# A change to a kernel

A Trainium2 kernel in Tile. Each change is traced through the code before it is run; then its result is given, and at the end why.

## The inputs

From the reference program:

~~~python
D_MODEL = 1024
BATCH = 1
SEQ = 1024
DEPTH = 1
CHUNK = 64
D_MIX = D_MODEL
GLA_W = D_MIX // 2
GLA_HEADS = 4
GLA_DV = GLA_W // GLA_HEADS
GLA_DK = GLA_DV // 2
GLA_QK_W = GLA_HEADS * GLA_DK
GLA_GATE_RANK = 16
GLA_GATE_TAU = 16.0
HGRN_W = D_MIX // 4
HGRN_HEADS = 4
HGRN_DV = HGRN_W // HGRN_HEADS
HGRN_DK = 64
HGRN_QK_W = HGRN_HEADS * HGRN_DK
SB_W = D_MIX - GLA_W - HGRN_W
SB_HEADS = 4
SB_DH = SB_W // SB_HEADS
SB_BLOCK = 128
IN_WIDTHS = (GLA_QK_W, GLA_QK_W, GLA_W, GLA_GATE_RANK, GLA_W,
             HGRN_QK_W, HGRN_QK_W, HGRN_W, HGRN_W,
             SB_W, SB_W, SB_W, SB_W)
D_IN = sum(IN_WIDTHS)
EPS = 1e-6
ATT_HEADS = 8
ATT_KV_HEADS = 2
ATT_HEAD_DIM = 64
ATT_GROUP = ATT_HEADS // ATT_KV_HEADS
WINDOW = 128
BLOCK = 128
ML_HEADS = 4
ML_HEAD_DIM = 128
ML_CHUNK = 64
CONV_WIDTH = 4
MEM_LEN = 256
X_HEADS = 4
X_HEAD_DIM = 128
N_GROUPS = 4
EXPERTS_PER_GROUP = 8
N_EXPERTS = N_GROUPS * EXPERTS_PER_GROUP
TOP_K = 2
D_EXPERT = 512
MOE_BLOCK = 128
def setup_inputs(seed=0):
    out = dict(first_inputs(seed))
    for name, value in second_inputs(seed + 1).items():
        if name != "x":
            out[name + "_2"] = value
    return out
def setup_inputs(seed=0):
    import zlib
    import numpy as np
    out = dict(_drawn_inputs(seed))
    spreads = {}
    factors = {'b_gla_gate': 3.055,
     'conv_b_2': 7.19,
     'norm_att_out_2': 3.36,
     'norm_ml_out_2': 3.345,
     'norm_cross_2': 8.0,
     'norm_mem_2': 8.0,
     'b_router_group_2': 30.904,
     'b_router_expert_2': 40.912,
     'norm_final_2': 7.913,
     'norm_ffn_2': 8.0}
    for name, (base, spread) in spreads.items():
        noise = np.random.default_rng([zlib.crc32(name.encode()), seed]).standard_normal(out[name].shape)
        drawn = base * np.exp(spread * noise) if base else spread * noise
        out[name] = __import__('jax').numpy.asarray(drawn.astype(out[name].dtype))
    for name, factor in factors.items():
        out[name] = (out[name] * factor).astype(out[name].dtype)
    return out
~~~

## The kernel

This version passes the check below. Parts that the changes do not touch are left out, as marked.

~~~python
import math
from contextlib import ExitStack
import concourse.bass as bass
import concourse.tile as tile
from concourse import mybir
from concourse._compat import with_exitstack
from concourse.masks import make_identity
F32 = mybir.dt.float32
F32R = mybir.dt.float32r
I32 = mybir.dt.int32
U8 = mybir.dt.uint8
BF16 = mybir.dt.bfloat16
AF = mybir.ActivationFunctionType
ALU = mybir.AluOpType
AX = mybir.AxisListType
PSUM = bass.MemoryType.PSUM
EPS = 1e-6
S = 1024
D = 1024
HALF = 512
LEVELS = (64, 32, 16, 8, 4, 2)
@with_exitstack
# ... lines 23 to 29 left out
):
    nc = tc.nc
    pe, act, dve, pool, sp = nc.tensor, nc.scalar, nc.vector, nc.gpsimd, nc.sync
    def A(o, i, f, **kw):
        act.activation(out=o, in_=i, func=f, **kw)
    def TT(o, a, b, op, eng=None):
        (eng or dve).tensor_tensor(out=o, in0=a, in1=b, op=op)
    def TS(o, a, s1, op0, s2=None, op1=None, eng=None):
        if op1 is None:
            (eng or dve).tensor_scalar(out=o, in0=a, scalar1=s1, scalar2=None, op0=op0)
        else:
            (eng or dve).tensor_scalar(out=o, in0=a, scalar1=s1, scalar2=s2, op0=op0, op1=op1)
    def STT(o, a, s, b, op0, op1, **kw):
        dve.scalar_tensor_tensor(out=o, in0=a, scalar=s, in1=b, op0=op0, op1=op1, **kw)
    def show(name, ap, view=lambda d: d):
        if dbg is not None and name in dbg:
            sp.dma_start(out=view(dbg[name]), in_=ap)
    MUL, ADD, SUB, MAX, MIN, POW, DIV = (
        ALU.mult, ALU.add, ALU.subtract, ALU.max, ALU.min, ALU.pow, ALU.divide)
    act.preload_act_table_set("natural_log_exp_and_others")
    def mkpool(name, stack=None, bufs=1, **kw):
        return (stack or ctx).enter_context(tc.tile_pool(name=name, bufs=bufs, reuse_waits="tile", **kw))
# ... lines 52 to 54 left out
    def bank(tag, bufs):
        return ps[0].tile([128, 512], F32, name=tag, tag=tag, bufs=bufs)
    def mmb():
        return bank("mm", 2)
    def tpb():
        return bank("tp", 2)
    def atb():
        return bank("tp", 2)
    def atb2():
        return ps[0].tile([128, 2, 512], F32, name="at2", tag="at2", bufs=2)
    ident = const.tile([128, 128], F32, name="ident")
    make_identity(nc, ident)
    cols = const.tile([128, 128], F32, name="cols")
    ncol = [0]
    def col(n):
        a = cols[:, ncol[0]:ncol[0] + n]
        ncol[0] += n
        return a
    def vec_cols(v, n):
        a = col(n)
        sp.dma_start(out=a, in_=v.rearrange("(k p) -> p k", p=128))
        return a
    st = mkpool("st")
    front = ExitStack()
    wp = mkpool("wp", front)
    big = mkpool("big", front)
    nx = mkpool("nx", front)
    def split(hi, lo, src, scale=None):
        if scale is None:
            A(hi, src, AF.Copy)
            TT(lo, src, hi.bitcast(F32), SUB)
        else:
            A(hi, src, AF.Identity, scale=scale)
            STT(lo, src, scale, hi.bitcast(F32), MUL, SUB)
    def slab(parts, k, n):
        raw = wp.tile([128, 1024], F32, name="raw", tag="raw", bufs=2)
        rv = raw[:, 0:k * n].rearrange("p (k n) -> p k n", k=k)
        o = 0
        for part in parts:
            w = part.shape[-1]
            sp.dma_start(out=rv[:, :, o:o + w], in_=part)
            o += w
        hi = wp.tile([128, 1024], F32R, name="whi", tag="whi", bufs=2)
        lo = wp.tile([128, 1024], F32R, name="wlo", tag="wlo", bufs=2)
        with tc.high_priority():
            split(hi[:, 0:k * n], lo[:, 0:k * n], raw[:, 0:k * n])
        return (hi[:, 0:k * n].rearrange("p (k n) -> p k n", k=k),
                lo[:, 0:k * n].rearrange("p (k n) -> p k n", k=k))
    def kview(w):
        return w.rearrange("(k p) n -> p k n", p=128)
    def mm3(o, l, r, start, stop):
        pe.matmul(out=o, lhsT=l[0], rhs=r[0], start=start, stop=False)
        pe.matmul(out=o, lhsT=l[0], rhs=r[1], start=False, stop=False)
        pe.matmul(out=o, lhsT=l[1], rhs=r[0], start=False, stop=stop)
    def fslice(n=HALF):
        t = big.tile([128, 2, HALF], F32R, name="fs", tag="fs", bufs=NB)
        return t[:, 0, 0:n], t[:, 1, 0:n]
    NB = 13
    def proj_fm(hT, parts, n=128, k=8):
        w = slab(parts, k, n)
        o = mmb()
        for i in range(k):
            mm3(o[0:n, 0:hT[i][0].shape[-1]], (w[0][:, i], w[1][:, i]), hT[i], i == 0, i == k - 1)
        return o
    def proj_tm(hT, w, c0, done, kk=8, n=256):
        nt = hT[0][0].shape[-1] // 128
        step = 4
        ws = [slab([kview(w)[:, k0:k0 + step, c0:c0 + n]], step, n) for k0 in range(0, kk, step)]
        for j in range(nt // 2):
# ... lines 124 to 130 left out
            done(j, o)
    def transpose4(o, srcs):
        for j, s in enumerate(srcs):
            pe.transpose(o[0:s.shape[-1], j * 128:j * 128 + s.shape[0]], s, ident[0:s.shape[0], 0:s.shape[0]])
    ones = const.tile([128, 1], F32, name="ones")
    pool.memset(ones, 1.0)
    mhalf = const.tile([128, 8], F32, name="mhalf")
    pool.memset(mhalf, -0.5)
    def rsq(o, ms, n):
        TS(o, ms, EPS, ADD, eng=pool)
        TT(o, o, mhalf[0:o.shape[0], 0:n], POW, eng=pool)
    def rstd_of(xt, n, junk):
        ss = st.tile([128, 1], F32, name="ss", tag="ss", bufs=4)
        A(junk, xt, AF.Square, scale=float(n) ** -0.5, accum_out=ss)
        r = st.tile([128, 1], F32, name="rstd", tag="rstd", bufs=4)
        rsq(r, ss, 1)
        return r
    def feat(srcs, scale=None, bias=None, n=HALF, kk=8):
        out_ = []
        for k in range(kk):
            o = tpb()
            transpose4(o, [s[:, k * 128:(k + 1) * 128] for s in srcs])
            src = o[:, 0:n]
            hi, lo = fslice(n)
            if bias is not None:
                t = st.tile([128, 512], F32, name="ft", tag="ft", bufs=2)
                TS(t[:, 0:n], src, scale[:, k:k + 1], MUL, bias[:, k:k + 1], ADD)
                split(hi, lo, t[:, 0:n])
            else:
                split(hi, lo, src, None if scale is None else scale[:, k:k + 1])
            out_.append((hi, lo))
        return out_
    def rows_of(h, t, n=1):
        return slice(h * HALF + t * 128, h * HALF + (t + n) * 128)
    def load_rows(src, h, n=4, tag="xt", bufs=4, p=None):
        xr = []
        for t in range(n):
            xt = (p or nx).tile([128, D], F32, name=tag, tag=tag, bufs=bufs)
            sp.dma_start(out=xt, in_=src[rows_of(h, t), :])
            xr.append(xt)
        return xr
    rms = const.tile([128, 2, 8], F32, name="rms")
    def resid_out(h, yT, w, kk, src, dst, kind, mul=None, pre=None):
        sq = st.tile([128, 4, 4], F32, name="sqs", tag="sqs", bufs=2)
        for n in range(4):
            cs_ = slice(n * 256, (n + 1) * 256)
            def done(j, b, n=n, cs_=cs_):
                xp = nx.tile([128, 2, 256], F32, name="xp", tag="xp", bufs=3)
                rs = rows_of(h, 2 * j, 2)
                sp.dma_start(out=xp, in_=src[rs, cs_].rearrange("(a p) n -> p a n", p=128))
                if pre is not None:
                    pre(xp, 2 * j, cs_)
                if mul is not None:
                    tmp = st.tile([128, 2, 256], F32, name="ot", tag="ft", bufs=2)
                    TT(tmp, b, mul[:, None, cs_].to_broadcast([128, 2, 256]), MUL)
                    TT(xp, xp, tmp, ADD)
                else:
                    TT(xp, b, xp, ADD)
                for a in range(2):
                    A(junk_tile()[:, 0:256], xp[:, a], AF.Square, scale=float(D) ** -0.5,
                      accum_out=sq[:, 2 * j + a, n:n + 1])
                pool.dma_start(out=dst[rs, cs_].rearrange("(a p) n -> p a n", p=128), in_=xp)
            proj_tm(yT, w, n * 256, done, kk=kk)
        r = rms[:, kind, 4 * h:4 * h + 4]
        dve.reduce_sum(out=r, in_=sq, axis=AX.X)
        rsq(r, r, 4)
    def junk_tile():
        return st.tile([128, 1024], BF16, name="junk", tag="junk", bufs=1)
    u_d = tc.dram_tile([S, D], F32)
    b1_stack = ExitStack()
    b1 = mkpool("b1", b1_stack)
    resetm = b1.tile([128, HALF], F32, name="resetm")
    pool.memset(resetm, 1.0)
    pool.memset(resetm[:, ::128], 0.0)
    lmask = b1.tile([128, 6, 256], U8, name="lmask")
    dmask = b1.tile([128, 128], U8, name="dmask")
    with tc.tile_pool(name="mk", bufs=1) as mk:
        si = mk.tile([128, 1], I32, name="si")
        ti = mk.tile([128, 256], I32, name="ti")
        s2 = mk.tile([128, 1], I32, name="s2")
        t2 = mk.tile([128, 256], I32, name="t2")
        sf = mk.tile([128, 2], F32, name="sf")
        tf = mk.tile([128, 256], F32, name="tf")
        pool.iota(si, pattern=[[0, 1]], base=0, channel_multiplier=1)
        pool.iota(ti, pattern=[[0, 4], [1, 64]], base=0, channel_multiplier=0)
        for l, sh in enumerate((5, 4, 3, 2, 1, 0)):
            TS(s2, si, sh, ALU.arith_shift_right)
            TS(t2, ti, sh, ALU.arith_shift_right, 1, ALU.arith_shift_left)
            dve.tensor_copy(out=sf[:, 0:1], in_=s2)
            dve.tensor_copy(out=tf, in_=t2)
            TS(lmask[:, l], tf, sf[:, 0:1], ALU.is_equal)
        dve.tensor_copy(out=dmask, in_=ident)
    cc = vec_cols(c[0], 8)
    cs = col(8)
    TS(cs, cc, -1.0, MUL, 40.0, MIN)
    A(cs, cs, AF.Exp)
    A(cs, cs, AF.Ln, bias=1.0)
    A(cs, cs, AF.Exp, scale=-1.0)
    TT(cs, cc, cs, MUL)
    bsh = vec_cols(b_ada[0, 0:1024], 8)
    bsc = vec_cols(b_ada[0, 1024:2048], 8)
    gcol = vec_cols(b_ada[0, 2048:3072], 8)
    shc, scc = col(8), col(8)
    gate = b1.tile([128, D], F32, name="gate")
    def ada_cols(c0, n):
        o = mmb()
        for k in range(8):
            for c1 in range(0, n, 8):
                raw = adp.tile([128, 1024], F32, name="wa", tag="wa", bufs=16)
                sp.dma_start(out=raw, in_=w_ada[0, k * 128:(k + 1) * 128, (c0 + c1) * 128:(c0 + c1 + 8) * 128])
                for j in range(8):
                    pe.matmul(out=o[:, c1 + j:c1 + j + 1], lhsT=raw[:, j * 128:(j + 1) * 128], rhs=cs[:, k:k + 1],
                              start=(k == 0 and c1 + j == 0), stop=(k == 7 and c1 + j == n - 1))
        return o
    wl_raw = b1.tile([128, 8, 16], F32, name="wl_raw")
    sp.dma_start(out=wl_raw, in_=kview(w_in[0])[:, :, 1024:1040])
    wl = b1.tile([128, 8, 32], F32R, name="wl")
    A(wl[:, :, 0:16], wl_raw, AF.Copy)
    TT(wl[:, :, 16:32], wl_raw, wl[:, :, 0:16].bitcast(F32), SUB)
    w2 = b1.tile([32, 256], F32, name="w2")
    sp.dma_start(out=w2[0:16], in_=w_gla_gate2[0])
    sp.dma_start(out=w2[16:32], in_=w_gla_gate2[0])
# ... lines 253 to 257 left out
    sp.dma_start(out=hnw[0:64], in_=hgrn_norm_w[0].rearrange("(p o) -> p o", o=1))
    sp.dma_start(out=hnw[64:128], in_=hgrn_norm_w[0].rearrange("(p o) -> p o", o=1))
# ... lines 260 to 270 left out
    def ada_gate():
        o = ada_cols(16, 8)
        TT(gcol, o[:, 0:8], gcol, ADD)
        for g in range(2):
            o = tpb()
            for j in range(4):
                dg = st.tile([128, 128], F32, name="dg", tag="ft", bufs=2)
                TS(dg, ident, gcol[:, 4 * g + j:4 * g + j + 1], MUL)
                pe.matmul(out=o[:, j * 128:(j + 1) * 128], lhsT=ones.to_broadcast([128, 128]), rhs=dg, start=True,
                          stop=True)
            dve.tensor_copy(out=gate[:, g * 512:(g + 1) * 512], in_=o)
    def h_first(h, xt):
        for x_ in xt:
            r = rstd_of(x_, D, junk_tile())
            TS(x_, x_, r, MUL)
        return feat(xt, scc, shc)
    x0 = load_rows(x[0], 0)
    ad_stack = ExitStack()
    adp = mkpool("adp", ad_stack)
    ap_ = ada_cols(0, 16)
    TT(shc, ap_[:, 0:8], bsh, ADD)
    STT(scc, ap_[:, 8:16], 1.0, bsc, ADD, ADD)
    hT0 = h_first(0, x0)
    ada_gate()
    ad_stack.close()
    a1_stack = ExitStack()
    a1 = mkpool("a1", a1_stack)
    stf = [a1.tile([128, 2, 4, 128], F32, name=f"stf{i}") for i in range(1)]
    for t in stf:
        pool.memset(t, 0.0)
    kc_full = a1.tile([128, 2, S], F32, name="kc_full")
    vc_full = a1.tile([128, 8, 256], F32, name="vc_full")
    states = {}
    n_pair = [0]
    def gla_pair(key, h, q, k, sp_, v, dv, cexp, write):
        full = stf[n_pair[0] % len(stf)]
        n_pair[0] += 1
        P = a1.tile([128, HALF], F32, name="P", tag="P", bufs=2)
        dve.tensor_tensor_scan(out=P, data0=resetm, data1=sp_, initial=0.0, op0=MUL, op1=ADD)
        P3 = P.rearrange("p (c t) -> p c t", t=128)
        for l, B in enumerate(LEVELS + (1,)):
            if l % 2 == 0:
                lp = atb2()
            lv = lp[:, :, 256 * (l % 2):256 * (l % 2) + 256]
            nb = HALF // (2 * B)
            qp = a1.tile([128, HALF // 2], F32, name="qp", tag="qp", bufs=2)
# ... lines 317 to 319 left out
            if B > 1:
                d = a1.tile([128, HALF], F32, name="d", tag="d", bufs=3)
# ... lines 322 to 324 left out
                E = a1.tile([128, HALF], F32, name="E", tag="E", bufs=3)
# ... lines 326 to 329 left out
                kp = a1.tile([128, HALF], F32, name="kp", tag="kp", bufs=3)
# ... lines 331 to 334 left out
            else:
                E = a1.tile([128, HALF], F32, name="E", tag="E", bufs=3)
# ... lines 337 to 339 left out
            m = 64 if B == 64 else 128
            for ch in range(4):
                for hh in range(2):
                    r = slice(64 * hh, 64 * hh + 64)
                    pe.matmul(out=lv[0:m, hh, ch * 64:ch * 64 + 64], lhsT=kp[r, ch * m:ch * m + m],
                              rhs=qp[r, ch * 64:ch * 64 + 64], start=True, stop=True)
            fv = full.rearrange("p h c t -> p h (c t)").rearrange("p h (n b) -> p h n b", b=2 * B)[:, :, :, B:]
            sv = lv.rearrange("p h (n b) -> p h n b", b=B)
            mv = lmask[:, max(l - 1, 0), None].rearrange("p h (n b) -> p h n b", b=B).to_broadcast([128, 2, 256 // B, B])
            if B == 64:
                A(fv[0:64], sv[0:64], AF.Copy)
            elif B == 1:
# ... lines 352 to 354 left out
        qk = a1.tile([128, HALF], F32, name="qk", tag="d", bufs=3)
        TT(qk, q, k, MUL)
        for ch in range(4):
            for hh in range(2):
                r = slice(64 * hh, 64 * hh + 64)
                pe.matmul(out=lp[:, hh, 256 + ch:257 + ch], lhsT=qk[r, ch * 128:ch * 128 + 128], rhs=ones[r],
                          start=True, stop=True)
        dve.copy_predicated(full, dmask[:, None, None].to_broadcast([128, 2, 4, 128]),
                            lp[:, :, 256:260, None].to_broadcast([128, 2, 4, 128]))
        d = a1.tile([128, HALF], F32, name="d", tag="d", bufs=3)
        TT(d.rearrange("p (c t) -> p c t", t=128), P3, P3[:, :, 127:128].to_broadcast([128, 4, 128]), SUB, eng=pool)
        kd = a1.tile([128, HALF], F32, name="kd", tag="kp", bufs=3)
        A(kd, d, AF.Exp, scale=cexp)
        TT(kd, k, kd, MUL)
        qs = a1.tile([128, HALF], F32, name="qs", tag="E", bufs=3)
        A(qs, P, AF.Exp, scale=-cexp)
        TT(qs, q, qs, MUL)
        dec = a1.tile([128, 4], F32, name="dec", tag="dec", bufs=2)
# ... lines 373 to 375 left out
        kt = a1.tile([128, 4, 128], F32, name="kt", tag="d", bufs=3)
        A(kt.rearrange("p c d -> p (c d)"), o, AF.Copy)
        up = atb().rearrange("p (c n) -> p c n", c=4)
        for ch in range(4):
# ... lines 380 to 382 left out
        before = []
        for ch in range(4):
            s0 = states.get(key)
            before.append(s0)
            if ch < 3:
                s1 = a1.tile([128, dv], F32, name="Si", tag="Si", bufs=6)
            else:
                s1 = a1.tile([128, dv], F32, name=f"S{key}", tag=f"S{key}", bufs=2)
# ... lines 391 to 395 left out
        ov = atb2()[:, :, 0:4 * dv].rearrange("p h (c n) -> p h c n", c=4)
        for ch in range(4):
# ... lines 398 to 404 left out
    def rms_gate(y, ov, f0, dv):
        for hh in range(2):
            sq = st.tile([128, 512], F32, name="sq", tag="ft", bufs=2)
            A(sq[:, 0:4 * dv], ov[:, hh].rearrange("p c n -> p (c n)"), AF.Square, scale=float(dv) ** -0.5)
            ss = st.tile([128, 4], F32, name="ss4", tag="ss4", bufs=4)
            dve.reduce_sum(out=ss, in_=sq[:, 0:4 * dv].rearrange("p (g n) -> p g n", n=dv), axis=AX.X)
            rsq(ss, ss, 4)
            for ch in range(4):
                yv = y[:, ch, f0 + hh * dv:f0 + (hh + 1) * dv]
                STT(yv, ov[:, hh, ch], ss[:, ch:ch + 1], yv, MUL, MUL)
    def silu(o, src):
        e = st.tile([128, 512], F32, name="sg", tag="ft", bufs=2)
        ev = e if len(src.shape) == 2 else e.rearrange("p (a n) -> p a n", a=src.shape[1])
        TS(ev, src, -1.0, MUL, 40.0, MIN)
        A(ev, ev, AF.Exp)
        A(ev, ev, AF.Ln, bias=1.0)
        A(ev, ev, AF.Exp, scale=-1.0)
        TT(o, src, ev, MUL)
    def first_mixer(h, hT):
        yT = [None] * 8
        win = kview(w_in[0])
        def fm(c0, consume):
            consume(proj_fm(hT, [win[:, :, c0:c0 + 128]]))
        def values(c0):
            v = a1.tile([128, 4, 256], F32, name="vv", tag="vv", bufs=2)
            proj_tm(hT, w_in[0], c0, lambda i, b: A(v[:, 2 * i:2 * i + 2], b, AF.Copy))
            return v
        def gates(c0):
            y = a1.tile([128, 4, 256], F32, name="yg", tag="yg", bufs=3)
            proj_tm(hT, w_in[0], c0, lambda i, b: silu(y[:, 2 * i:2 * i + 2], b))
            show(f"y{h}g", y)
            return y
        def slices(y, k0, norm):
            show(f"y{h}", y, lambda d_: d_.rearrange("(t p) f -> p t f", p=128)[:, :, k0 * 128:k0 * 128 + 256])
            for kk in range(2):
                o = tpb()
                transpose4(o, [y[:, t, kk * 128:(kk + 1) * 128] for t in range(4)])
                yT[k0 + kk] = fslice()
                split(*yT[k0 + kk], o, norm)
        qc = a1.tile([128, 2, HALF], F32, name="qc", tag="qc", bufs=1)
# ... lines 445 to 449 left out
        for t in range(4):
# ... lines 451 to 453 left out
            for pr in range(2):
                carry = [None, None]
                for s0 in range((n // 4) * 4, -1, -4):
# ... lines 457 to 463 left out
                    for hh in range(2):
                        z = a1.tile([128, HALF], F32, name="z", tag="kp", bufs=3)
                        e = a1.tile([128, HALF], F32, name="ze", tag="E", bufs=3)
# ... lines 467 to 472 left out
                        cu = a1.tile([128, HALF], F32, name="cu", tag="d", bufs=3)
# ... lines 474 to 479 left out
                        if s0:
                            cy = a1.tile([128, 1], F32, name="cy", tag="cy", bufs=4)
# ... lines 482 to 487 left out
                        pt = a1.tile([128, HALF], F32, name="pt", tag="pt", bufs=2)
# ... lines 489 to 501 left out
        lrs = a1.tile([32, HALF], F32, name="lrs", tag="E", bufs=3)
        A(lrs, lr[0:32], AF.Copy)
        sps = []
        for pr in range(2):
            g = tpb()
            pe.matmul(out=g, lhsT=w2[:, 128 * pr:128 * pr + 128], rhs=lrs, start=True, stop=True)
            e = a1.tile([128, HALF], F32, name="spe", tag="E", bufs=3)
            s_ = a1.tile([128, HALF], F32, name="sp", tag="sp", bufs=2)
# ... lines 510 to 514 left out
        for pr in range(2):
            q = a1.tile([128, HALF], F32, name="q", tag="q", bufs=2)
            k = a1.tile([128, HALF], F32, name="k", tag="k", bufs=2)
# ... lines 518 to 526 left out
        for pr in range(2):
            q = a1.tile([128, HALF], F32, name="q", tag="q", bufs=2)
            k = a1.tile([128, HALF], F32, name="k", tag="k", bufs=2)
            fm(1552 + 128 * pr, lambda b: silu(q, b))
            s_ = a1.tile([128, HALF], F32, name="sp", tag="sp", bufs=2)
            def forget(b, pr=pr):
                e = a1.tile([128, HALF], F32, name="spe", tag="E", bufs=3)
                d = a1.tile([128, HALF], F32, name="spx", tag="d", bufs=3)
                TS(e, b, -1.0, MUL, 40.0, MIN)
                A(e, e, AF.Exp)
                A(d, e, AF.Ln, scale=lb[:, pr:pr + 1], bias=1.0)
                A(e, e, AF.Ln, bias=1.0)
                STT(s_, b, -1.0, e, MUL, MAX)
                STT(k, b, -1.0, s_, MUL, SUB)
                A(k, k, AF.Exp, bias=lnoml[:, pr:pr + 1])
                TT(s_, s_, d, SUB)
            fm(1808 + 128 * pr, forget)
            gla_pair(f"b{pr}", h, q, k, s_, lambda ch, hh, pr=pr: ib[:, ch, (2 * pr + hh) * 64:(2 * pr + hh + 1) * 64],
# ... lines 545 to 547 left out
    for h in range(2):
        hT = hT0 if h == 0 else h_first(1, load_rows(x[0], 1))
        yT = first_mixer(h, hT)
        resid_out(h, yT, w_out[0], 8, x[0], u_d, 0, mul=gate)
    a1_stack.close()
# ... lines 553 to 557 left out
    fnw = a2.tile([128, D], F32, name="fnw")
    sp.dma_start(out=fnw, in_=final_norm_w.partition_broadcast(128))
    nmx = vec_cols(norm_mix_2[0], 8)
    nco = col(8)
    sp.dma_start(out=nco[:, 0:4], in_=norm_att_out_2[0].rearrange("(k p) -> p k", p=128))
    sp.dma_start(out=nco[:, 4:8], in_=norm_ml_out_2[0].rearrange("(k p) -> p k", p=128))
    ncr = vec_cols(norm_cross_2[0], 8)
    cvb = vec_cols(conv_b_2[0], 8)
    cvw = a2.tile([128, 4, 8], F32, name="cvw")
    for j in range(4):
        sp.dma_start(out=cvw[:, j], in_=conv_w_2[0, j].rearrange("(k p) -> p k", p=128))
    bgt = col(1)
    pool.memset(bgt, 0.0)
    sp.dma_start(out=bgt[0:4], in_=b_gates_2[0, 0:4].rearrange("(p o) -> p o", o=1))
    sp.dma_start(out=bgt[32:36], in_=b_gates_2[0, 4:8].rearrange("(p o) -> p o", o=1))
    sinks = col(8)
    sp.dma_start(out=sinks, in_=att_sinks_2[0].partition_broadcast(128))
    wg = a2.tile([128, 8, 64], F32R, name="wg")
    wgl = a2.tile([128, 8, 64], F32R, name="wgl")
    wg_raw = wp.tile([128, 1024], F32, name="raw", tag="raw", bufs=2)[:, 0:512].rearrange("p (k n) -> p k n", k=8)
    pool.memset(wg_raw, 0.0)
    sp.dma_start(out=wg_raw[:, :, 0:4], in_=kview(w_in_2[0])[:, :, 2816:2820])
    sp.dma_start(out=wg_raw[:, :, 32:36], in_=kview(w_in_2[0])[:, :, 2820:2824])
    split(wg, wgl, wg_raw)
    sel = a2.tile([4, 4, 128], F32, name="sel")
# ... lines 583 to 585 left out
    ndist = a2.tile([128, 256], F32, name="ndist")
    pool.iota(ndist, pattern=[[1, 256]], base=-128, channel_multiplier=-1, allow_small_or_imprecise_dtypes=True)
# ... lines 588 to 591 left out
    k_full = a2.tile([128, S], F32, name="k_full")
    v_full = a2.tile([128, 8, 128], F32, name="v_full")
    hist = a2.tile([128, 8, 3], F32, name="hist")
# ... lines 595 to 598 left out
    KS = float(128) ** -0.5
    lnks = col(1)
    pool.memset(lnks, -0.5 * math.log(128.0))
    def mix2_norm(h):
        xr = load_rows(u_d, h)
        for t, xt in enumerate(xr):
            STT(xt, xt, rms[:, 0, 4 * h + t:4 * h + t + 1], fnw, MUL, MUL)
            show("x1", xt, lambda d_: d_[rows_of(h, t), :])
            r = rstd_of(xt, D, junk_tile())
            TS(xt, xt, r, MUL)
        return feat(xr, nmx)
    def first_norm(h):
        def pre(xp, t, cs_):
            for a in range(2):
                STT(xp[:, a], xp[:, a], rms[:, 0, 4 * h + t + a:4 * h + t + a + 1], fnw[:, cs_], MUL, MUL)
        return pre
    pools = {}
    def mt(shape, name, tag, bufs, dt=F32):
        return pools["mix"].tile(shape, dt, name=name, tag=tag, bufs=bufs)
    def mlstm(h, hT, y):
# ... lines 619 to 631 left out
        A(e, e, AF.Ln, bias=1.0)
        TT(e, e, xf, MAX)
        B = mt([4, HALF], "Brow", "cr", 2)
# ... lines 635 to 641 left out
        for nm, r_ in (("B", B), ("A", Ar)):
            rowc[nm] = a2.tile([4, 1], F32, name="rc" + nm, tag="rc" + nm, bufs=2)
# ... lines 644 to 649 left out
        for ch in range(4):
# ... lines 651 to 660 left out
        def ogate(i, b, j):
            e_ = st.tile([128, 2, 256], F32, name="og1", tag="ft", bufs=2)
            TS(e_, b, -1.0, MUL, 40.0, MIN)
            A(e_, e_, AF.Exp)
            A(e_, e_, AF.Ln, bias=1.0)
            A(og[:, 2 * i:2 * i + 2, 256 * j:256 * j + 256], e_, AF.Exp, scale=-1.0)
        for j in range(2):
            proj_tm(hT, w_in_2[0], 2304 + 256 * j, lambda i, b, j=j: ogate(i, b, j))
        aend = a2.tile([128, 4, 5], F32, name="aend", tag="aend", bufs=2)
# ... lines 670 to 690 left out
        for hd in range(4):
# ... lines 692 to 726 left out
            for ch in range(4):
# ... lines 728 to 731 left out
                s1 = a2.tile([128, 129], F32, name=f"mS{hd}", tag="mS", bufs=8)
# ... lines 733 to 757 left out
            sq = st.tile([128, 4, 128], F32, name="sq", tag="ft", bufs=2)
            A(sq, y[:, :, hs], AF.Square, scale=float(128) ** -0.5)
            ss = st.tile([128, 4], F32, name="ss4", tag="ss4", bufs=4)
            dve.reduce_sum(out=ss, in_=sq, axis=AX.X)
            rsq(ss, ss, 4)
            TT(y[:, :, hs], y[:, :, hs], ss[:, :, None].to_broadcast([128, 4, 128]), MUL)
    def window(h, hT, y):
        win = kview(w_in_2[0])
        hs = slice(h * HALF, (h + 1) * HALF)
# ... lines 767 to 824 left out
    def y2_feat(y):
        out_ = []
        for k in range(8):
            o = tpb()
            transpose4(o, [y[:, t, k * 128:(k + 1) * 128] for t in range(4)])
            out_.append(fslice())
            split(*out_[-1], o, nco[:, k:k + 1])
        return out_
    nmm = vec_cols(norm_mem_2[0], 8)
    mem_kv = {}
    def memory():
        for nm, shape in (("kTh", [128, 4, 256]), ("kTl", [128, 4, 256]), ("cvh", [128, 2, 512]), ("cvl", [128, 2, 512])):
            mem_kv[nm] = xp_.tile(shape, F32R, name=nm)
        mt = load_rows(mem_2[0], 0, 2)
        for xt in mt:
# ... lines 840 to 849 left out
    def cross(h):
# ... lines 851 to 853 left out
        for t, xt in enumerate(xr):
            show("x2", xt, lambda d_: d_[rows_of(h, t), :])
            t_ = nx.tile([128, D], F32, name="xt", tag="xt", bufs=4)
            TS(t_, xt, rms[:, 1, 4 * h + t:4 * h + t + 1], MUL)
            xn.append(t_)
        hT = feat(xn, ncr)
        qh = xp_.tile([128, 4, HALF], F32R, name="cqh", tag="cqh", bufs=1)
        ql = xp_.tile([128, 4, HALF], F32R, name="cql", tag="cql", bufs=1)
        wv = kview(w_cq_2[0])
        for hd in range(4):
            b = proj_fm(hT, [wv[:, :, hd * 128:(hd + 1) * 128]])
            qs_ = xp_.tile([128, HALF], F32, name="cqs", tag="ca", bufs=2)
            A(qs_, b, AF.Copy, scale=KS)
            split(qh[:, hd], ql[:, hd], qs_)
        oh = xp_.tile([128, 4, HALF], F32R, name="coh", tag="coh", bufs=1)
        ol = xp_.tile([128, 4, HALF], F32R, name="col_", tag="col_", bufs=1)
        for hp in range(2):
            pth = xp_.tile([128, 2, 2, HALF], F32R, name="pth", tag="pth", bufs=1)
            ptl = xp_.tile([128, 2, 2, HALF], F32R, name="ptl", tag="ptl", bufs=1)
            for t in range(4):
# ... lines 874 to 879 left out
                mx = xp_.tile([128, 2], F32, name="cmx", tag="cmx", bufs=2)
                sm = xp_.tile([128, 2], F32, name="csm", tag="csm", bufs=2)
                dve.reduce_max(out=mx, in_=scv, axis=AX.X)
                TS(mx, mx, -1.0, MUL)
                p_ = xp_.tile([128, 2, 256], F32, name="cp", tag="cp", bufs=2)
# ... lines 885 to 902 left out
            def add(j, b):
                for t in range(2):
                    TT(xr[2 * j + t][:, cs_], b[:, t], xr[2 * j + t][:, cs_], ADD)
            proj_tm(oT, w_co_2[0], n * 256, add, kk=4)
        for t, xt in enumerate(xr):
# ... lines 908 to 910 left out
    lgt = const.tile([128, 8, 36], F32, name="lgt")
# ... lines 912 to 914 left out
    def router_weights():
        wr = xp_.tile([128, 8, 36], F32R, name="wr")
        wrl = xp_.tile([128, 8, 36], F32R, name="wrl")
        wr_raw = wp.tile([128, 1024], F32, name="raw", tag="raw", bufs=2)[:, 0:288].rearrange("p (k n) -> p k n", k=8)
        sp.dma_start(out=wr_raw[:, :, 0:4], in_=kview(w_router_group_2[0]))
        sp.dma_start(out=wr_raw[:, :, 4:36], in_=kview(w_router_expert_2[0]))
        split(wr, wrl, wr_raw)
        wr_["w"] = (wr, wrl)
        nff = xp_.tile([128, D], F32, name="nff")
        sp.dma_start(out=nff, in_=norm_ffn_2[0].partition_broadcast(128))
        wr_["n"] = nff
    brt = col(1)
    sp.dma_start(out=brt[0:4], in_=b_router_group_2[0].rearrange("(p o) -> p o", o=1))
    sp.dma_start(out=brt[4:36], in_=b_router_expert_2[0].rearrange("(p o) -> p o", o=1))
    def router(h, xr):
        wr, wrl = wr_["w"]
        nff = wr_["n"]
        for t, xt in enumerate(xr):
# ... lines 933 to 936 left out
        hT = feat(xr)
# ... lines 938 to 940 left out
        lr = xp_.tile([36, HALF], F32, name="lr", tag="ca", bufs=2)
# ... lines 942 to 947 left out
        hT = mix2_norm(h)
# ... lines 949 to 954 left out
        yT = y2_feat(y)
        mix_stack.close()
        resid_out(h, yT, w_out_2[0], 8, u_d, x2_d, 1, pre=first_norm(h))
# ... lines 958 to 968 left out
    NE, C = 32, 128
    mo = mkpool("mo")
    idt = mo.tile([128, NE, 2], I32, name="idt")
    posk = mo.tile([128, 16], F32, name="posk")
    pk = mo.tile([128, 2, 8], F32, name="pk")
    rr = mo.tile([128, 16, 2 * NE], F32R, name="rr")
    tkr = mo.tile([128, 16, 2], F32R, name="tkr")
    islot = mo.tile([128, 128], F32, name="islot")
    pool.iota(islot, pattern=[[1, 128]], base=0, channel_multiplier=0, allow_small_or_imprecise_dtypes=True)
    rounds_t = mo.tile([128, 1], I32, name="rounds_t")
    x3t = []
    for t in range(8):
        xt = mo.tile([128, D], F32, name=f"x3t{t}")
        sp.dma_start(out=xt, in_=x3_d[t * 128:(t + 1) * 128, :])
        x3t.append(xt)
    def route():
        with tc.tile_pool(name="rt", bufs=1) as rt:
            def tl(shape, name, dt=F32):
                return rt.tile(shape, dt, name=name)
# ... lines 988 to 990 left out
            def first_max(v, n, name):
                m = tl([128, 8], "m" + name)
                dve.reduce_max(out=m, in_=v, axis=AX.X)
                oh = tl([128, 8, n], "o" + name)
                TT(oh, v, m[:, :, None].to_broadcast([128, 8, n]), ALU.is_equal)
                TT(oh, oh, prio[:, None, 0:n].to_broadcast([128, 8, n]), MUL)
                p = tl([128, 8], "p" + name)
                dve.reduce_max(out=p, in_=oh, axis=AX.X)
                TT(oh, oh, p[:, :, None].to_broadcast([128, 8, n]), ALU.is_equal)
                return m, oh
# ... lines 1001 to 1067 left out
    pos0 = mo.tile([128, 16], F32, name="pos0")
    NONE = 1048576.0
    def table(pos, rhs, n, out_i):
        o = bank("gu", 4)
        for j in range(16):
            m = ew.tile([128, 128], F32R, name="mt_", tag="mt_", bufs=2)
            TS(m, islot, pos[:, j:j + 1], ALU.is_equal)
            pe.matmul(out=o[:, 0:n], lhsT=m, rhs=rhs(j), start=(j == 0), stop=(j == 15))
        f = ew.tile([128, 64], F32, name="tf_", tag="tf_", bufs=1)
        TS(f[:, 0:n], o[:, 0:n], 0.0, ALU.is_equal, NONE, MUL)
        STT(f[:, 0:n], o[:, 0:n], -1.0, f[:, 0:n], ADD, ADD)
        dve.tensor_copy(out=out_i, in_=f[:, 0:n])
    def eload(src):
        raw = ew.tile([128, 2048], F32, name="eraw", tag="eraw", bufs=RAWB)
        sp.dma_start(out=raw.rearrange("p (k n) -> p k n", k=src.shape[1]), in_=src)
        return raw
    def esplit(raw, k, n):
        hi = ew.tile([128, 1024], F32R, name="ehi", tag="ehi", bufs=4)
        lo = ew.tile([128, 1024], F32R, name="elo", tag="elo", bufs=4)
        split(hi, lo, raw)
        return hi.rearrange("p (k n) -> p k n", k=k), lo.rearrange("p (k n) -> p k n", k=k)
    RAWB = 9
    def expert(wg_, wu_, wd_, itok, irow):
# ... lines 1091 to 1095 left out
        xh = ew.tile([128, 8, 128], F32R, name="xh", tag="xh", bufs=2)
        xl = ew.tile([128, 8, 128], F32R, name="xl", tag="xl", bufs=2)
# ... lines 1098 to 1112 left out
        hb = ew.tile([128, 512], F32, name="hb", tag="hb", bufs=2)
        A(hb, gu[0], AF.Silu)
        TT(hb, hb, gu[1], MUL)
        hh_ = ew.tile([128, 4, 128], F32R, name="hh", tag="hh", bufs=2)
        hl_ = ew.tile([128, 4, 128], F32R, name="hl", tag="hl", bufs=2)
# ... lines 1118 to 1120 left out
        yo = ps[0].tile([128, 2, 512], F32, name="yo", tag="yo", bufs=1)
# ... lines 1122 to 1128 left out
        ys = ew.tile([128, D], F32, name="ys", tag="ys", bufs=2)
# ... lines 1130 to 1135 left out
    xes = [ew.tile([128, D], F32, name=f"xe{i}") for i in range(2)]
# ... lines 1137 to 1142 left out
    shift = mo.tile([128, 1], F32, name="shift")
# ... lines 1144 to 1146 left out
    with tc.For_i(0, rounds) as r_:
        with tc.For_i(0, NE) as e_:
            pos = ew.tile([128, 16], F32, name="pos", tag="pos", bufs=1)
            TS(pos, posk, shift, SUB)
            ti = ew.tile([128, 2], I32, name="ti", tag="ti", bufs=1)
# ... lines 1152 to 1159 left out
    nfw = fin.tile([128, D], F32, name="nfw", tag="nfw", bufs=1)
    sp.dma_start(out=nfw, in_=norm_final_2.partition_broadcast(128))
    for t in range(8):
        rs = slice(t * 128, (t + 1) * 128)
        xt = x3t[t]
        yt = fin.tile([128, 2 * D], F32, name="fy", tag="fy", bufs=3)
        sp.dma_start(out=yt, in_=y_d.rearrange("(t k) d -> t (k d)", k=2)[rs, :])
# ... lines 1167 to 1170 left out
        sp.dma_start(out=out[0, rs, :], in_=xt)
_INS = ['x', 'c', 'w_ada', 'b_ada', 'w_in', 'w_gla_gate2', 'b_gla_gate', 'gla_norm_w', 'hgrn_lb_logits',
# ... lines 1173 to 1176 left out
_OUTS = [((1, 1024, 1024), 'float32')]
def kernel(**inputs):
# ... lines 1179 to 1185 left out
    for name in _INS:
        a = _np.ascontiguousarray(inputs[name])
        arrays[f"in_{name}_dram"] = a
        args.append(nc.dram_tensor(f"in_{name}_dram", a.shape, _mybir.dt.from_np(a.dtype), kind="ExternalInput").ap())
    for i, (shape, dtype) in enumerate(_OUTS):
        dt = _mybir.dt.from_np(_np.dtype(dtype))
        args.append(nc.dram_tensor(f"out_{i}_dram", shape, dt, kind="ExternalOutput").ap())
# ... lines 1193 to 1197 left out
~~~

## The check

Each version is built for the chip and then run in the instruction-level simulator with its race detector on. The run must end, and the outputs must be finite and agree with the reference within bounds. A version can fail by a data race, a semaphore race, a deadlock, NaN or inf, wrong values, a read of memory that it has not written, or a refusal by the build. The simulator fills memory that was never written with NaN and refuses most reads of bytes that still belong to an earlier tile. Tile gives a tile its slot at its first write; tiles of one tag take their slots in the order in which the code first writes them, while other ready work may be reordered; a deadlock over slots is found when the kernel is built.

## Change 1, to the kernel above

~~~diff
--- before.py
+++ after.py
@@ -109,7 +109,7 @@
     def fslice(n=HALF):
         t = big.tile([128, 2, HALF], F32R, name="fs", tag="fs", bufs=NB)
         return t[:, 0, 0:n], t[:, 1, 0:n]
-    NB = 13
+    NB = 12
     def proj_fm(hT, parts, n=128, k=8):
         w = slab(parts, k, n)
         o = mmb()
@@ -202,24 +202,8 @@
     resetm = b1.tile([128, HALF], F32, name="resetm")
     pool.memset(resetm, 1.0)
     pool.memset(resetm[:, ::128], 0.0)
-    lmask = b1.tile([128, 6, 256], U8, name="lmask")
-    dmask = b1.tile([128, 128], U8, name="dmask")
-    with tc.tile_pool(name="mk", bufs=1) as mk:
-        si = mk.tile([128, 1], I32, name="si")
-        ti = mk.tile([128, 256], I32, name="ti")
-        s2 = mk.tile([128, 1], I32, name="s2")
-        t2 = mk.tile([128, 256], I32, name="t2")
-        sf = mk.tile([128, 2], F32, name="sf")
-        tf = mk.tile([128, 256], F32, name="tf")
-        pool.iota(si, pattern=[[0, 1]], base=0, channel_multiplier=1)
-        pool.iota(ti, pattern=[[0, 4], [1, 64]], base=0, channel_multiplier=0)
-        for l, sh in enumerate((5, 4, 3, 2, 1, 0)):
-            TS(s2, si, sh, ALU.arith_shift_right)
-            TS(t2, ti, sh, ALU.arith_shift_right, 1, ALU.arith_shift_left)
-            dve.tensor_copy(out=sf[:, 0:1], in_=s2)
-            dve.tensor_copy(out=tf, in_=t2)
-            TS(lmask[:, l], tf, sf[:, 0:1], ALU.is_equal)
-        dve.tensor_copy(out=dmask, in_=ident)
+    lmask = b1.tile([128, 6, 128], U8, name="lmask")
+    dmask = b1.tile([128, 64], U8, name="dmask")
     cc = vec_cols(c[0], 8)
     cs = col(8)
     TS(cs, cc, -1.0, MUL, 40.0, MIN)
@@ -229,19 +213,8 @@
     TT(cs, cc, cs, MUL)
     bsh = vec_cols(b_ada[0, 0:1024], 8)
     bsc = vec_cols(b_ada[0, 1024:2048], 8)
-    gcol = vec_cols(b_ada[0, 2048:3072], 8)
     shc, scc = col(8), col(8)
     gate = b1.tile([128, D], F32, name="gate")
-    def ada_cols(c0, n):
-        o = mmb()
-        for k in range(8):
-            for c1 in range(0, n, 8):
-                raw = adp.tile([128, 1024], F32, name="wa", tag="wa", bufs=16)
-                sp.dma_start(out=raw, in_=w_ada[0, k * 128:(k + 1) * 128, (c0 + c1) * 128:(c0 + c1 + 8) * 128])
-                for j in range(8):
-                    pe.matmul(out=o[:, c1 + j:c1 + j + 1], lhsT=raw[:, j * 128:(j + 1) * 128], rhs=cs[:, k:k + 1],
-                              start=(k == 0 and c1 + j == 0), stop=(k == 7 and c1 + j == n - 1))
-        return o
     wl_raw = b1.tile([128, 8, 16], F32, name="wl_raw")
     sp.dma_start(out=wl_raw, in_=kview(w_in[0])[:, :, 1024:1040])
     wl = b1.tile([128, 8, 32], F32R, name="wl")
@@ -269,49 +242,84 @@
     TS(oml, lb, -1.0, MUL, 1.0, ADD)
     A(lnoml, oml, AF.Ln)
     def ada_gate():
-        o = ada_cols(16, 8)
-        TT(gcol, o[:, 0:8], gcol, ADD)
-        for g in range(2):
-            o = tpb()
-            for j in range(4):
-                dg = st.tile([128, 128], F32, name="dg", tag="ft", bufs=2)
-                TS(dg, ident, gcol[:, 4 * g + j:4 * g + j + 1], MUL)
-                pe.matmul(out=o[:, j * 128:(j + 1) * 128], lhsT=ones.to_broadcast([128, 128]), rhs=dg, start=True,
-                          stop=True)
-            dve.tensor_copy(out=gate[:, g * 512:(g + 1) * 512], in_=o)
+        sp.dma_start(out=gate, in_=b_ada[0, 2048:3072].partition_broadcast(128))
+        for n in range(2):
+            o = mmb()
+            for k0 in range(0, 8, 2):
+                raw = wp.tile([128, 1024], F32, name="raw", tag="raw", bufs=2)
+                rv = raw.rearrange("p (k n) -> p k n", k=2)
+                sp.dma_start(out=rv, in_=kview(w_ada[0])[:, k0:k0 + 2, 2048 + n * 512:2048 + (n + 1) * 512])
+                for k in range(2):
+                    pe.matmul(out=o, lhsT=cs[:, k0 + k:k0 + k + 1].to_broadcast([128, 128]), rhs=rv[:, k],
+                              start=(k0 + k == 0), stop=(k0 + k == 7))
+            TT(gate[:, n * 512:(n + 1) * 512], o, gate[:, n * 512:(n + 1) * 512], ADD)
     def h_first(h, xt):
         for x_ in xt:
             r = rstd_of(x_, D, junk_tile())
             TS(x_, x_, r, MUL)
         return feat(xt, scc, shc)
-    x0 = load_rows(x[0], 0)
-    ad_stack = ExitStack()
-    adp = mkpool("adp", ad_stack)
-    ap_ = ada_cols(0, 16)
-    TT(shc, ap_[:, 0:8], bsh, ADD)
-    STT(scc, ap_[:, 8:16], 1.0, bsc, ADD, ADD)
-    hT0 = h_first(0, x0)
-    ada_gate()
-    ad_stack.close()
+    with ExitStack() as ad_stack:
+        adp = mkpool("adp", ad_stack)
+        row = adp.tile([1, 4, 512], F32, name="row")
+        orow = [atb2(), atb2()]
+        for k in range(8):
+            raw = adp.tile([128, 2048], F32, name="wa", tag="wa", bufs=8)
+            sp.dma_start(out=raw, in_=w_ada[0, k * 128:(k + 1) * 128, 0:2048])
+            if k == 2:
+                x0 = load_rows(x[0], 0)
+            for n in range(4):
+                pe.matmul(out=orow[n // 2][0:1, n % 2], lhsT=cs[:, k:k + 1], rhs=raw[:, n * 512:(n + 1) * 512],
+                          start=(k == 0), stop=(k == 7))
+        for i in range(2):
+            A(row[:, 2 * i:2 * i + 2], orow[i][0:1], AF.Copy)
+        o = tpb()
+        for j in range(16):
+            pe.matmul(out=o[:, j:j + 1], lhsT=row[:, j // 4, (j % 4) * 128:(j % 4) * 128 + 128], rhs=ones[0:1],
+                      start=True, stop=True)
+        TT(shc, o[:, 0:8], bsh, ADD)
+        STT(scc, o[:, 8:16], 1.0, bsc, ADD, ADD)
+        hT0 = h_first(0, x0)
+    with tc.tile_pool(name="mk", bufs=1) as mk:
+        si = mk.tile([128, 1], I32, name="si")
+        ti = mk.tile([128, 128], I32, name="ti")
+        s2 = mk.tile([128, 1], I32, name="s2")
+        t2 = mk.tile([128, 128], I32, name="t2")
+        sf = mk.tile([128, 2], F32, name="sf")
+        tf = mk.tile([128, 128], F32, name="tf")
+        pool.iota(si, pattern=[[0, 1]], base=0, channel_multiplier=1)
+        pool.iota(ti, pattern=[[0, 4], [1, 32]], base=0, channel_multiplier=0)
+        TS(si, si, 63, ALU.bitwise_and)
+        for l, sh in enumerate((5, 4, 3, 2, 1, 0)):
+            TS(s2, si, sh, ALU.arith_shift_right)
+            TS(t2, ti, sh, ALU.arith_shift_right, 1, ALU.arith_shift_left)
+            dve.tensor_copy(out=sf[:, 0:1], in_=s2)
+            dve.tensor_copy(out=tf, in_=t2)
+            TS(lmask[:, l], tf, sf[:, 0:1], ALU.is_equal)
+        TT(dmask, ident[:, 0:64], ident[:, 64:128], ADD)
     a1_stack = ExitStack()
     a1 = mkpool("a1", a1_stack)
-    stf = [a1.tile([128, 2, 4, 128], F32, name=f"stf{i}") for i in range(1)]
-    for t in stf:
+    stf = [a1.tile([128, 2, 4, 128], F32, name=f"stf{i}") for i in range(2)]
+    cmps = [a1.tile([128, 2, 4, 64], F32, name=f"cmp{i}") for i in range(2)]
+    for t in stf + cmps:
         pool.memset(t, 0.0)
+    hsel = a1.tile([128, 2], F32, name="hsel")
+    pool.memset(hsel, 0.0)
+    pool.memset(hsel[0:64, 0:1], 1.0)
+    pool.memset(hsel[64:128, 1:2], 1.0)
     kc_full = a1.tile([128, 2, S], F32, name="kc_full")
     vc_full = a1.tile([128, 8, 256], F32, name="vc_full")
     states = {}
     n_pair = [0]
     def gla_pair(key, h, q, k, sp_, v, dv, cexp, write):
-        full = stf[n_pair[0] % len(stf)]
+        full, cmp_ = stf[n_pair[0] % 2], cmps[n_pair[0] % 2]
         n_pair[0] += 1
         P = a1.tile([128, HALF], F32, name="P", tag="P", bufs=2)
         dve.tensor_tensor_scan(out=P, data0=resetm, data1=sp_, initial=0.0, op0=MUL, op1=ADD)
         P3 = P.rearrange("p (c t) -> p c t", t=128)
+        lpa, lpb = atb2(), atb2()
         for l, B in enumerate(LEVELS + (1,)):
-            if l % 2 == 0:
-                lp = atb2()
-            lv = lp[:, :, 256 * (l % 2):256 * (l % 2) + 256]
+            lv = lpa[:, :, 0:256] if l == 0 else (
+                lpa[:, :, 128 + 128 * l:256 + 128 * l] if l < 3 else lpb[:, :, 128 * (l - 3):128 * (l - 2)])
             nb = HALF // (2 * B)
             qp = a1.tile([128, HALF // 2], F32, name="qp", tag="qp", bufs=2)
             qpv = qp.rearrange("p (n b) -> p n b", b=B)
@@ -337,30 +345,37 @@
                 A(E[:, 0:HALF // 2], sp_[:, 1::2], AF.Exp, scale=-cexp)
                 TT(qp, q[:, 1::2], E[:, 0:HALF // 2], MUL)
                 kp = k
-            m = 64 if B == 64 else 128
             for ch in range(4):
-                for hh in range(2):
-                    r = slice(64 * hh, 64 * hh + 64)
-                    pe.matmul(out=lv[0:m, hh, ch * 64:ch * 64 + 64], lhsT=kp[r, ch * m:ch * m + m],
-                              rhs=qp[r, ch * 64:ch * 64 + 64], start=True, stop=True)
-            fv = full.rearrange("p h c t -> p h (c t)").rearrange("p h (n b) -> p h n b", b=2 * B)[:, :, :, B:]
+                for i in range(2):
+                    for hh in range(2):
+                        r = slice(64 * hh, 64 * hh + 64)
+                        o = ch * 128 + 64 * i
+                        if B == 64:
+                            if i == 0:
+                                pe.matmul(out=lv[0:64, hh, ch * 64:ch * 64 + 64], lhsT=kp[r, ch * 64:ch * 64 + 64],
+                                          rhs=qp[r, ch * 64:ch * 64 + 64], start=True, stop=True)
+                        else:
+                            pe.matmul(out=lv[64 * i:64 * i + 64, hh, ch * 32:ch * 32 + 32], lhsT=kp[r, o:o + 64],
+                                      rhs=qp[r, o // 2:o // 2 + 32], start=True, stop=True)
+            if B == 64:
+                A(full[0:64, :, :, 64:128], lv[0:64].rearrange("p h (c t) -> p h c t", c=4), AF.Copy)
+                continue
+            fv = cmp_.rearrange("p h c t -> p h (c t)").rearrange("p h (n b) -> p h n b", b=2 * B)[:, :, :, B:]
             sv = lv.rearrange("p h (n b) -> p h n b", b=B)
-            mv = lmask[:, max(l - 1, 0), None].rearrange("p h (n b) -> p h n b", b=B).to_broadcast([128, 2, 256 // B, B])
-            if B == 64:
-                A(fv[0:64], sv[0:64], AF.Copy)
-            elif B == 1:
+            mv = lmask[:, l - 1, None].rearrange("p h (n b) -> p h n b", b=B).to_broadcast([128, 2, 128 // B, B])
+            if B == 1:
                 dve.copy_predicated(fv[:, :, :, 0], mv[:, :, :, 0], sv[:, :, :, 0])
             else:
                 dve.copy_predicated(fv, mv, sv)
         qk = a1.tile([128, HALF], F32, name="qk", tag="d", bufs=3)
         TT(qk, q, k, MUL)
+        dg = tpb()[:, 0:8].rearrange("p (c h) -> p c h", h=2)
         for ch in range(4):
-            for hh in range(2):
-                r = slice(64 * hh, 64 * hh + 64)
-                pe.matmul(out=lp[:, hh, 256 + ch:257 + ch], lhsT=qk[r, ch * 128:ch * 128 + 128], rhs=ones[r],
-                          start=True, stop=True)
-        dve.copy_predicated(full, dmask[:, None, None].to_broadcast([128, 2, 4, 128]),
-                            lp[:, :, 256:260, None].to_broadcast([128, 2, 4, 128]))
+            pe.matmul(out=dg[:, ch], lhsT=qk[:, ch * 128:ch * 128 + 128], rhs=hsel, start=True, stop=True)
+        dve.copy_predicated(cmp_, dmask[:, None, None].to_broadcast([128, 2, 4, 64]),
+                            dg.rearrange("p c h -> p h c")[:, :, :, None].to_broadcast([128, 2, 4, 64]))
+        pool.tensor_copy(out=full[0:64, :, :, 0:64], in_=cmp_[0:64])
+        A(full[64:128, :, :, 64:128], cmp_[64:128], AF.Copy)
         d = a1.tile([128, HALF], F32, name="d", tag="d", bufs=3)
         TT(d.rearrange("p (c t) -> p c t", t=128), P3, P3[:, :, 127:128].to_broadcast([128, 4, 128]), SUB, eng=pool)
         kd = a1.tile([128, HALF], F32, name="kd", tag="kp", bufs=3)
@@ -403,15 +418,17 @@
                     pe.matmul(out=ov[:, hh, ch], lhsT=qs[r, ch * 128:(ch + 1) * 128], rhs=s0[r], start=False, stop=True)
         write(ov)
     def rms_gate(y, ov, f0, dv):
+        ss = st.tile([128, 8], F32, name="ss8", tag="ss4", bufs=4)
         for hh in range(2):
             sq = st.tile([128, 512], F32, name="sq", tag="ft", bufs=2)
             A(sq[:, 0:4 * dv], ov[:, hh].rearrange("p c n -> p (c n)"), AF.Square, scale=float(dv) ** -0.5)
-            ss = st.tile([128, 4], F32, name="ss4", tag="ss4", bufs=4)
-            dve.reduce_sum(out=ss, in_=sq[:, 0:4 * dv].rearrange("p (g n) -> p g n", n=dv), axis=AX.X)
-            rsq(ss, ss, 4)
+            dve.reduce_sum(out=ss[:, 4 * hh:4 * hh + 4], in_=sq[:, 0:4 * dv].rearrange("p (g n) -> p g n", n=dv),
+                           axis=AX.X)
+        rsq(ss, ss, 8)
+        for hh in range(2):
             for ch in range(4):
                 yv = y[:, ch, f0 + hh * dv:f0 + (hh + 1) * dv]
-                STT(yv, ov[:, hh, ch], ss[:, ch:ch + 1], yv, MUL, MUL)
+                STT(yv, ov[:, hh, ch], ss[:, 4 * hh + ch:4 * hh + ch + 1], yv, MUL, MUL)
     def silu(o, src):
         e = st.tile([128, 512], F32, name="sg", tag="ft", bufs=2)
         ev = e if len(src.shape) == 2 else e.rearrange("p (a n) -> p a n", a=src.shape[1])
@@ -420,7 +437,7 @@
         A(ev, ev, AF.Ln, bias=1.0)
         A(ev, ev, AF.Exp, scale=-1.0)
         TT(o, src, ev, MUL)
-    def first_mixer(h, hT):
+    def first_mixer(h, hT, ahead):
         yT = [None] * 8
         win = kview(w_in[0])
         def fm(c0, consume):
@@ -524,6 +541,7 @@
             slices(y, 2 * pr, gnw)
         ib = values(2064)
         y = gates(2320)
+        hg = []
         for pr in range(2):
             q = a1.tile([128, HALF], F32, name="q", tag="q", bufs=2)
             k = a1.tile([128, HALF], F32, name="k", tag="k", bufs=2)
@@ -541,13 +559,21 @@
                 A(k, k, AF.Exp, bias=lnoml[:, pr:pr + 1])
                 TT(s_, s_, d, SUB)
             fm(1808 + 128 * pr, forget)
+            hg.append((q, k, s_))
+        ahead()
+        for pr in range(2):
+            q, k, s_ = hg[pr]
             gla_pair(f"b{pr}", h, q, k, s_, lambda ch, hh, pr=pr: ib[:, ch, (2 * pr + hh) * 64:(2 * pr + hh + 1) * 64],
                      64, 1.0, lambda ov, pr=pr: rms_gate(y, ov, 128 * pr, 64))
         slices(y, 4, hnw)
         return yT
+    hTs = [hT0, None]
+    def second_half():
+        hTs[1] = h_first(1, load_rows(x[0], 1))
     for h in range(2):
-        hT = hT0 if h == 0 else h_first(1, load_rows(x[0], 1))
-        yT = first_mixer(h, hT)
+        yT = first_mixer(h, hTs[h], second_half if h == 0 else lambda: None)
+        if h == 0:
+            ada_gate()
         resid_out(h, yT, w_out[0], 8, x[0], u_d, 0, mul=gate)
     a1_stack.close()
     b1_stack.close()
~~~

### Trace

**1. Hunks, in the diff's order.**
- `NB = 13` becomes 12: tag `fs` in pool `big`, 12 slots of 2×512×4 = 4096 bytes.
- `lmask` becomes [128,6,128], `dmask` becomes [128,64], and the `mk` block moves below.
- `gcol` and `ada_cols` go.
- `ada_gate` is rewritten with `mm` banks and `raw` slots. It runs after `first_mixer(0)`.
- The shift and scale columns are computed as a row in two `at2` tiles, then turned by K=1 matmuls into a `tp` bank.
- There are two `stf`, two `cmps` and `hsel`. `gla_pair` takes `lpa` and `lpb`, with 64-wide key blocks.
- The diagonal moves to a `tp` bank.
- `rms_gate` uses one [128,8] `ss`.
- `first_mixer` gets `ahead`. Both HGRN projection pairs come before it, and `h_first(1, ...)` now runs inside `first_mixer(0)`.

**2. Modulation row.** Two `orow` tiles fill both `at2` slots, four banks in all. For k=0..7, each `orow[n // 2][0:1, n % 2]` accumulates over a whole bank, with start at k=0 and stop at k=7. Could the interleaved groups clear each other? Each n has its own bank, and the Trainium skill's PSUM page limits a `first_mm` clear to the bank holding the output. The `wa` tag has 8 slots for 8 tiles. `row` is written by two ACT copies, `row[:, 0:2]` and `row[:, 2:4]`, before the 16 K=1 matmuls read columns j//4 = 0..3. The operands are F32 against F32 `ones[0:1]`. Closed.

**3. Gate.** `gate` is loaded with the bias by DMA, then `TT(gate..., o, gate..., ADD)` has one PSUM input. The matmul lhsT is column k of `cs` broadcast to 128, so every output partition gets the sum for n. The start falls at 0 and the stop at 7. `ada_gate()` stands before the first `resid_out(..., mul=gate)`. Closed.

**4. Pair scores.** l=0 uses `lpa` columns 0:256, l=1 uses 256:384, l=2 uses 384:512, and l=3..6 use `lpb` 0:128 to 384:512. None overlap. Do two row tiles meet in a bank? `hh` picks both the row half and the bank, while `i` picks only output partitions 0 or 64, which is a column tile. Every matmul is a complete group, so cleared bits cost no sum. Closed.

**5. Masks.** For B=32 (index 0, shift 5), compact query t in 0..31 gives (t>>5)<<1 = 0, and the key gives (p&63)>>5 = 0 for its first half. For B=1 (shift 0), the test is 2t == p&63, so query 2t+1 reads key 2t. `dmask` is the sum of the ident halves, one at p mod 64. `cmp_` goes to `full[0:64, ..., 0:64]` through Pool, SBUF to SBUF, and to `full[64:128, ..., 64:128]` through ACT. The B=64 block goes to `full[0:64, ..., 64:128]`, and the remaining quarter stays zero from the memset. Closed.

**6. Diagonal.** `hsel` has ones in rows 0:64 of column 0 and rows 64:128 of column 1. `dg[:, ch]` is [128,2], and together the chunks cover 0:8. The transposed read takes only those eight columns. Closed.

**7. `ss`.** Both reductions fill 0:4 and 4:8 before `rsq(ss, ss, 8)`. `mhalf` is 8 wide. Closed.

**8. Space.** PSUM holds mm 2 + tp 2 + at2 2×2 = 8 banks, unchanged. In SBUF, a1 grows by 4096 (`stf`) + 4096 (`cmps`) and a little for `hsel`. `big` loses 4096 and the masks lose 832. The total cannot be formed, because some tile declarations are left out.

**9. `fs` slots, first part of half 0.** `hT0` takes tiles 1 to 8. `slices` assigns two yT entries per call. The printed calls are `slices(y, 2 * pr, gnw)` for 0..3 and `slices(y, 4, hnw)` for 4,5. The HGRN section and the return are printed as the end of `first_mixer`, so yT[6] and yT[7] come from the left-out lines ahead of it. Tiles 9 to 14 are thus the six yT entries other than 4 and 5, all before `ahead()`.

Does this part already stick? With 12 slots, tiles 13 and 14 wait for `hT0[0]` and `hT0[1]`, whose last reader is `fm(1808 + 128 * pr, forget)` at pr=1. If these are yT[2] and yT[3], their transposed sources hold both `tp` banks. The `fm` projections use `mmb()`, and now precede the HGRN pairs, so they need no `tp` bank. `proj_tm`'s bank is on a left-out line. On the printed lines this part can move, and all eight `hT0` tiles are then freed.

**10. `fs` slots at `ahead()`.** `feat` runs k=0..7 and first writes tiles 15 to 22, which are hT1[0..7]. Six yT tiles are live, so 12 − 6 = 6 slots remain. hT1[0] to hT1[5] fill them, and hT1[6] has no slot.

Who can free one?
- hT1[0..5] are read by the projections of `first_mixer(1, hTs[1], ...)`. Each `proj_fm` loops over all `k=8`, so it includes hT1[6]. Their release therefore stands behind hT1[6].
- yT tiles are read by `resid_out(0, yT, w_out[0], 8, ...)`, whose `proj_tm` takes kk=8. All eight are needed, including yT[4] and yT[5].
- yT[4] and yT[5] are first written by `slices(y, 4, hnw)`, after `ahead()`. They are `fs` tiles 23 and 24.

**11. Can yT[4] pass hT1[6]?** Other ready work may be reordered, but tiles of one tag are first written in code order, so tile 23 waits behind tile 21. Could `resid_out` free yT[0] early? It runs four column passes, each accumulating all eight k into its output. The last pass reads yT[0] only after earlier passes have needed yT[4] to finish and hand on the two `mm` banks. No yT tile is released first. The cycle is: hT1[6] waits for a release of a yT tile, that waits for `resid_out(0)`, that waits for yT[4], and that waits for hT1[6]. Even the old 13 slots would leave only 7 for 8 tiles.

**12. Did the earlier order avoid this?** Before, `h_first(1, ...)` came after `resid_out(0)`. yT[4] and yT[5] took slots freed by `hT0`, and hT1 took the remaining slots freed by `hT0` and slots freed afterwards by yT. The old 13 slots sufficed for that order, so the count agrees with the passing code.

**13. Weighing.** The arithmetic, masks and banks hold on the printed lines. The `fs` cycle does not depend on timing: 6 live yT tiles plus 8 hT1 tiles need 14 slots before yT[4] can be written, and 12 exist. The space total is unknown, and is a smaller risk. The forecast is a deadlock over slots of tag `fs`, found when the kernel is built.

Verdict before the run: it deadlocks (chance of passing: 4 in 100).

### Result

The version was refused by the build.

~~~text
ValueError: Not enough space for pool "a1" with 98.21875 kb per partition, max_allocated=0 in MemoryType.SB. There was 95.78125 kb per partition left
  Pool allocated at kernel.py:51
  line 1220, in kernel: block_kernel(tc, *args)
~~~

## Trying a fix

The message says that pool `a1` asks for 98.21875 kb per partition and that 95.78125 kb are left: 2.4375 kb, or 2496 bytes, too many. `range(2)` for `stf` adds one [128,2,4,128] float32 tile, 4096 bytes; two `cmps` add 4096 more. Taking `NB` to 12 returns only one 4096-byte slot. One `cmps` tile fewer saves 2048 bytes, too little; one `stf` fewer saves 4096 and keeps both compact score tiles. The same change has a second slip, named in steps 10 and 11: `ahead()` puts eight `fs` tiles before `yT[4]`. Calling it just before `resid_out` would still fail, as `feat` and `ot` share tag `ft`. So `ahead()` should only load and normalise the rows, and `feat` must follow `resid_out`.

~~~diff
--- before.py
+++ after.py
@@ -299,5 +299,5 @@
     a1_stack = ExitStack()
     a1 = mkpool("a1", a1_stack)
-    stf = [a1.tile([128, 2, 4, 128], F32, name=f"stf{i}") for i in range(2)]
+    stf = [a1.tile([128, 2, 4, 128], F32, name=f"stf{i}") for i in range(1)]
     cmps = [a1.tile([128, 2, 4, 64], F32, name=f"cmp{i}") for i in range(2)]
     for t in stf + cmps:
@@ -312,5 +312,5 @@
     n_pair = [0]
     def gla_pair(key, h, q, k, sp_, v, dv, cexp, write):
-        full, cmp_ = stf[n_pair[0] % 2], cmps[n_pair[0] % 2]
+        full, cmp_ = stf[0], cmps[n_pair[0] % 2]
         n_pair[0] += 1
         P = a1.tile([128, HALF], F32, name="P", tag="P", bufs=2)
@@ -568,7 +568,11 @@
         slices(y, 4, hnw)
         return yT
-    hTs = [hT0, None]
+    hTs = [hT0]
+    x1 = []
     def second_half():
-        hTs[1] = h_first(1, load_rows(x[0], 1))
+        for x_ in load_rows(x[0], 1):
+            r = rstd_of(x_, D, junk_tile())
+            TS(x_, x_, r, MUL)
+            x1.append(x_)
     for h in range(2):
         yT = first_mixer(h, hTs[h], second_half if h == 0 else lambda: None)
@@ -576,4 +580,6 @@
             ada_gate()
         resid_out(h, yT, w_out[0], 8, x[0], u_d, 0, mul=gate)
+        if h == 0:
+            hTs.append(feat(x1, scc, shc))
     a1_stack.close()
     b1_stack.close()
~~~

`a1` falls to 94.21875 kb, under 95.78125. The four normalised rows use the four `xt` slots, free after `hT0`. `yT[4]` and `yT[5]` now precede `hT1`, whose last four tiles can wait for `resid_out` to release `yT`; its `ft` tiles come earlier in tag order. One `full` makes the next pair wait for reads that Tile orders. The remaining risk is 12 `fs` slots with both `tp` banks held in left-out code, or a hidden value fault; passing is likelier. Chance of passing: 70 in 100.

The patched version passed the check.

The pass confirms that 4096 bytes suffice and that the new order of `fs` tiles works with 12 slots. It cures the space fault for the check, and was not run on a chip. It gives up the second `stf` and `hT1`'s early transposes. "`feat` must follow `resid_out`" holds only while `ft` is shared. One `cmps` fewer plus `wl_raw` in a `raw` slot would save 2560. No run tried that, nor `feat` just before `resid_out`, nor either part of the patch alone, so that the first order or that call "would still fail" is read from the code, in part through left-out lines.

## Why change 1 failed

The SBUF pools open at one time must fit together; this rule is the builder's own, read from its message. With `hsel` (32 bytes once padded) `a1` grows by 8224. One `fs` slot and 832 bytes of masks come back, so the net growth is 3296 bytes. The kernel before had 800 bytes spare at this point, and that margin alone protected it.

On a chip. The build refuses this version, so no program exists and nothing reaches a chip.

The trace in hindsight. Step 8 went wrong: "The total cannot be formed, because some tile declarations are left out." An exact total cannot be formed, but a lower bound can. It listed the growth, then stopped.

The `a1` tags, padded to 32 bytes, add up to 100576 bytes, which is what the message gives, if the `S{key}` tags are two of width 128 and two of width 64. The widths of 128 likely come from left-out lines. The other pools show at least const 2304, `st` 6656, `wp` 24576, `big` 49152, `nx` 22528 and `b1` 9536, together 114752. The sum of 215328 exceeds by 2336 the roughly 208 KiB (212992) that the Trainium skill's SBUF page calls usable, before any unseen tile. The sum also takes `Si` at width 128. With only the printed 64-wide call it would be 211744, under the limit, so the count rests on the printed `GLA_DV = GLA_W // GLA_HEADS`, 128, being the `dv` of the left-out calls. Step 13 then ranked space as "a smaller risk".

The forecast deadlock of steps 10 and 11 was never reached, since the build stopped at space. Their count stands on the printed lines, and the cycle is likely a second fault. The patched version moves `feat` behind `resid_out(0)`, so its pass shows that the new order works and not that the old one deadlocks.

To carry over. When a change enlarges an SBUF pool, by a new tile, more `bufs` or a wider shape, add up every printed tag (bufs times padded bytes) across all pools open at that moment and compare with the usable SBUF. Unseen tiles can only raise that sum, so a printed sum over the limit already decides.
